# Modulated convolution and recurrent mixing block with routed expert feed-forward

A Trainium2 kernel in Tile, and a series of changes to it. Each change is traced through the code, then its result is given.

The front part normalises and modulates the input, then runs a gated convolution branch, a recurrent branch and two gates; the float32 operands that `mms` multiplies are split into high and low F32R parts, and `tc.keep_in_program_order` fixes the order of its early instructions. The routed part ranks the experts, gathers tokens into slots with one-hot matmuls (`sg`, `hg`), runs seven expert groups through `up` and `down`, and scatters the results back into `xt`. Expert weights arrive in chunks whose tiles cycle through the tags `b8`, `raw`, `wh` and `wl` in the order of the string `PAT`, and each `load(ne)` follows the matmuls that read `ne` chunks. Tokens that exceed an expert's slots are handled by `extra_pair` under nested `tc.If` blocks. Tile's semaphores order the engines, and the slots of a tag are handed out in the order in which the code first writes its tiles.

## The inputs

The reference program's inputs, by name, type and shape:

~~~text
x: float32 [1, 256, 1024]
c: float32 [1, 1024]
ctx: float32 [1, 256, 1024]
c_ctx: float32 [1024]
w_ada: float32 [1, 1024, 6144]
b_ada: float32 [1, 6144]
g_mix: float32 [1, 1024]
w_in: float32 [1, 1024, 6144]
b_in: float32 [1, 6144]
conv_w: float32 [1, 31, 1024]
conv_b: float32 [1, 1024]
ln_g: float32 [1, 1024]
ln_b: float32 [1, 1024]
w_pa: float32 [1, 1024, 1024]
lru_conv_w: float32 [1, 4, 1024]
lru_conv_b: float32 [1, 1024]
w_r_f: float32 [1, 8, 128, 128]
b_r_f: float32 [1, 8, 128]
w_i_f: float32 [1, 8, 128, 128]
b_i_f: float32 [1, 8, 128]
lam_f: float32 [1, 1024]
w_r_b: float32 [1, 8, 128, 128]
b_r_b: float32 [1, 8, 128]
w_i_b: float32 [1, 8, 128, 128]
b_i_b: float32 [1, 8, 128]
lam_b: float32 [1, 1024]
w_pb: float32 [1, 1024, 1024]
w_o: float32 [1, 1024, 1024]
g_ffn: float32 [1, 1024]
w_grp: float32 [1, 1024, 4]
b_grp: float32 [1, 4]
w_er: float32 [1, 1024, 16]
b_er: float32 [1, 16]
w_gate: float32 [1, 16, 1024, 512]
w_up: float32 [1, 16, 1024, 512]
w_down: float32 [1, 16, 512, 1024]
g_final: float32 [1024]
~~~

## The kernel

This version passes the check below. Parts that the changes do not touch are left out, as marked.

~~~python
from contextlib import ExitStack
import concourse.bass as bass
import concourse.tile as tile
from concourse import mybir
from concourse._compat import with_exitstack
F32 = mybir.dt.float32
F32R = mybir.dt.float32r
BF = mybir.dt.bfloat16
I32 = mybir.dt.int32
AF = mybir.ActivationFunctionType
ALU = mybir.AluOpType
AX = mybir.AxisListType
PSUM = bass.MemoryType.PSUM
D = 1024
N = 256
NEXP = 16
FE = 512
EPS = 1e-6
XR0 = 3072
CAP = 64
STATIC = (8, 9, 10, 11)
NB = 15
NT = 7
NR = 4
NE = 8
L1, L2, L3, L4 = 5, 1, 3, 1
RANKS = (2, 4, 0, 8, 6)
LN2 = 0.6931471805599453
LN2_HI = 355.0 / 512.0
@with_exitstack
def hybrid_block(ctx: ExitStack, tc: tile.TileContext, a, out):
    nc = tc.nc
    V, S, P, T = nc.vector, nc.scalar, nc.gpsimd, nc.tensor
    dma, dma2, dma3 = nc.sync.dma_start, nc.scalar.dma_start, nc.gpsimd.dma_start
    in_order = [True]
    def io(ins):
        if in_order[0]:
            tc.keep_in_program_order(ins)
        return ins
    def pool(stack, name, side="left", **kw):
        return stack.enter_context(tc.tile_pool(name=name, bufs=1, side=side, **kw))
    cp = pool(ctx, "const")
    bp = pool(ctx, "big")
    wp = pool(ctx, "weights")
    front = ctx.enter_context(ExitStack())
    fp = pool(front, "front")
    ps = ctx.enter_context(tc.tile_pool(name="ps", bufs=1, space=PSUM))
    def big(shape, dt, name):
        return bp.tile(list(shape), dt, name=name, tag="b8", bufs=NB)
    def tmp(shape, dt=F32, name="t2"):
        return cp.tile(list(shape), dt, name=name, tag="t2", bufs=NT)
    def bank(tag, bufs, shape=(128, 512), dt=F32):
        return ps.tile(list(shape), dt, name=tag, tag=tag, bufs=bufs)
    def accum(i):
        return bank(("acca", "accb")[i % 2], 2)
    def misc(shape=(128, 512), dt=F32):
        return bank("misc", 2, shape, dt)
    def side_bank(shape=(128, 512)):
        return bank("side", 2, shape)
    def raw_tile(shape):
        return wp.tile(list(shape), F32, name="raw", tag="raw", bufs=NR)
    def bcast_rows(ap, n):
        return bass.AP(tensor=ap.tensor, offset=ap.offset, ap=[[0, 128], [1, n]])
    def after(ins, event):
        tc.add_manual_dep(ins.ins, event.ins.name,
                          mybir.DependencyInfo(mybir.DependencyClass.NoSync, mybir.DependencyReason.DATA),
                          reason="prefetch order")
    cc = cp.tile([128, 8, 2], F32, name="cc")
    io(dma(cc[:, :, 0], a["c"][0].rearrange("(p k) -> p k", k=8)))
    io(dma2(cc[:, :, 1], a["c_ctx"].rearrange("(p k) -> p k", k=8)))
    xt = big([128, 2, D], F32, "xt")
    xv = a["x"][0].rearrange("(b p) d -> p b d", p=128)
    io(dma(xt, xv))
    wada = a["w_ada"][0].rearrange("(p k) c -> p k c", k=8)
    jp = tmp([128, 128], I32, name="jp")
    io(P.iota(jp, pattern=[[1, 128]], base=0, channel_multiplier=-1))
    slots0 = cp.tile([128, 129], F32, name="slots0")
    io(P.iota(slots0, pattern=[[1, 129]], base=0, channel_multiplier=0,
           allow_small_or_imprecise_dtypes=True))
    slots = slots0[:, 1:129]
    ident = cp.tile([128, 128], F32, name="ident")
    io(V.tensor_scalar(ident, jp, 0.0, None, op0=ALU.is_equal))
    utri = cp.tile([128, 128], BF, name="utri")
    io(V.tensor_scalar(utri, jp, 0.0, None, op0=ALU.is_gt))
    onesb = cp.tile([128, 128], BF, name="onesb")
    io(V.memset(onesb, 1.0))
    tri4 = cp.tile([128, 4, 4], F32, name="tri4")
    io(V.tensor_tensor(tri4, slots0[:, 0:4, None].to_broadcast([128, 4, 4]),
                       slots0[:, None, 0:4].to_broadcast([128, 4, 4]), op=ALU.is_gt))
    inv = fp.tile([128, 128], F32, name="inv")
    io(V.memset(inv, 1.0 / D))
    bsel = fp.tile([44, 12], F32R, name="bsel")
    io(V.tensor_scalar(bsel, jp[0:44, 0:12], 0.0, None, op0=ALU.is_equal))
    io(V.tensor_scalar(bsel[32:44, :], jp[32:44, 32:44], 0.0, None, op0=ALU.is_equal))
    rsel = fp.tile([128, 4], F32, name="rsel")
    idh = ident.rearrange("p (h i r) -> p h i r", h=2, i=2)
    io(V.tensor_tensor(rsel.rearrange("p (i r) -> p i r", i=2), idh[:, 0, :, 0:2], idh[:, 1, :, 0:2], op=ALU.add))
    bhl = fp.tile([44, 512], F32R, name="bhl")
    io(V.tensor_scalar(bhl, slots0[0:44, 0:1].to_broadcast([44, 512]), 0.0, None, op0=ALU.mult))
    th = cp.tile([128, 8, 2], F32, name="th")
    io(S.activation(th, cc, AF.Tanh, scale=0.5))
    sc = fp.tile([128, 8, 32], F32, name="sc")
    io(V.memset(sc, 0.0))
    io(V.scalar_tensor_tensor(th, th, 1.0, cc, op0=ALU.add, op1=ALU.mult))
    io(V.tensor_scalar(sc[:, :, 0:2], th, 0.5, None, op0=ALU.mult))
    bada = a["b_ada"][0].rearrange("(g j c) -> g j c", j=4, c=512)
    adas = tc.dram_tile([2, 4, 512], F32, name="adas")
    def ada_group(g):
        arow = tmp([128, 512], name="arow")
        brow = tmp([128, 512], name="brow")
        for j in range(4):
            dma(brow[32 * j:32 * j + 1, :], bada[g, j:j + 1])
        pm = misc()
        for k in range(8):
            w = raw_tile([128, 2048])
            dma(w, wada[:, k, 2048 * g:2048 * g + 2048])
            for j in range(4):
                T.matmul(pm[32 * j:32 * j + 1, :], sc[:, k, 0:1], w[:, 512 * j:512 * j + 512],
                         start=(k == 0), stop=(k == 7))
            yield
        for j in range(4):
            o = arow[32 * j:32 * j + 1, :]
            V.tensor_tensor(o, pm[32 * j:32 * j + 1, :], brow[32 * j:32 * j + 1, :], op=ALU.add)
            dma(adas[g - 1, j:j + 1], o)
    side_work = []
    def step():
        while side_work:
            try:
                return next(side_work[0])
            except StopIteration:
                side_work.pop(0)
# ... lines 132 to 134 left out
    rows = big([128, 2, D], F32, "rows")
    VI, NV, small_loads = {}, 0, []
    brows = tmp([12, 512], name="brows")
    rows3 = rows[0:3, 1]
# ... lines 139 to 153 left out
    def some_small(n):
        for dst, src in small_loads[:n]:
            io(dma(dst, src))
        del small_loads[:n]
    def wload(src):
        raw = raw_tile((128, 4, 512))
        io(dma(raw, src))
        return raw
# ... lines 162 to 170 left out
    def wload(src):
        raw = raw_tile((128, 4, 512))
        io(dma(raw, src))
        return raw
    MAGIC = 0x5F3759DF
    def rsqrt(m, shape, alloc, e=V):
        y = alloc(shape, "rsy")
        t = alloc(shape, "rst")
        h = alloc(shape, "rsh")
        io(e.tensor_scalar(y.bitcast(I32), m.bitcast(I32), 1, None, op0=ALU.logical_shift_right))
        io(e.tensor_scalar(y.bitcast(I32), y.bitcast(I32), -1, MAGIC, op0=ALU.mult, op1=ALU.add))
        io(e.tensor_scalar(h, m, -0.5, None, op0=ALU.mult))
        for _ in range(3):
            io(e.tensor_tensor(t, y, y, op=ALU.mult))
            io(e.tensor_tensor(t, t, h, op=ALU.mult))
            io(e.scalar_tensor_tensor(y, t, 1.5, y, op0=ALU.add, op1=ALU.mult))
        return y
    def row_rstd(ssq, name):
        m = cp.tile([128, 2], F32, name=name)
        io(V.tensor_scalar(m, ssq, EPS, None, op0=ALU.add))
        return rsqrt(m, [128, 2], lambda s, n: cp.tile(s, F32, name=name + n))
    xnT = [big([128, 4, 512], F32, f"xnT{i}") for i in range(2)]
    def norm_scaled(si, src):
        xn = big([128, 2, D], F32, "xn")
        ssq = cp.tile([128, 2], F32, name=f"ssq{si}")
        for b in range(2):
            io(S.activation(xn[:, b], src[:, b], AF.Square, scale=1.0 / 32.0, accum_out=ssq[:, b:b + 1]))
        rs = row_rstd(ssq, f"rm{si}")
        for b in range(2):
            io(S.activation(xn[:, b], src[:, b], AF.Copy, scale=rs[:, b:b + 1]))
        return xn
    def norm_turned(si, xn):
        for b in range(2):
            for h in range(2):
                pt = misc((128, 4, 128))
                for q in range(4):
                    t = 4 * h + q
                    io(T.transpose(pt[:, q, :], xn[:, b, 128 * t:128 * t + 128], ident))
                c0 = 256 * si + 128 * b
                io(V.tensor_copy(xnT[h][:, :, c0:c0 + 128], pt))
    xn_x = norm_scaled(1, xt)
    hxh, hxl = [], []
    for i in range(2):
        hxh.append(big([128, 4, 512], F32R, f"hxh{i}"))
        hxl.append(big([128, 4, 512], F32R, f"hxl{i}"))
    v3 = cp.tile([128, 8, 3], F32, name="v3")
    mod = cp.tile([128, 2, 2, 8], F32, name="mod")
    gsc = cp.tile([128, 2, 8], F32, name="gsc")
    def modulate(rr, c0, ts):
        hxs = {}
        for t in ts:
            hxs[t] = tmp([128, 256], name="hxt")
            io(V.tensor_scalar(hxs[t], xnT[t // 4][:, t % 4, c0:c0 + 256], gsc[:, rr, t:t + 1], mod[:, 0, rr, t:t + 1],
                               op0=ALU.mult, op1=ALU.add))
            io(S.activation(hxh[t // 4][:, t % 4, c0:c0 + 256], hxs[t], AF.Copy))
        for t in ts:
            hi, lo = (x[t // 4][:, t % 4, c0:c0 + 256] for x in (hxh, hxl))
            io((V if rr == 0 else P).tensor_tensor(lo, hxs[t], hi.bitcast(F32), op=ALU.subtract))
    def modulation_sums(s4):
        pm = misc((128, 256))
        for k in range(8):
            for i in range(2):
                r = 64 * (k % 2) + 32 * i
                io(T.matmul(pm[r:r + 32, :], sc[:, k], wsc[s4, i][:, k], start=(k < 2), stop=(k > 5)))
        return pm
    def modulation(s4, pm):
# ... lines 237 to 240 left out
        for q in range(2):
            io(T.matmul(pa[:, q].rearrange("p i r -> p (i r)"), arow[:, 128 * q:128 * q + 128], rsel,
                        start=True, stop=True))
        io(V.tensor_tensor(mod[:, :, :, ts], pa.rearrange("p q i r -> p i r q"),
                        v3[:, ts, 1:3].rearrange("p q i -> p i q")[:, :, None].to_broadcast([128, 2, 2, 2]), op=ALU.add))
        io(V.scalar_tensor_tensor(gsc[:, :, ts], mod[:, 1, :, ts], 1.0,
                               v3[:, None, ts, 0].to_broadcast([128, 2, 2]), op0=ALU.add, op1=ALU.mult))
        modulate(0, 256, (2 * s4, 2 * s4 + 1))
    lo_share = [2]
    def wsplit(raw):
        hi = wp.tile([128, 4, 512], F32R, name="wh", tag="wh", bufs=2)
        lo = wp.tile([128, 4, 512], F32R, name="wl", tag="wl", bufs=2)
        for ks in (slice(0, 2), slice(2, 4)):
            io(S.activation(hi[:, ks], raw[:, ks], AF.Copy))
        n = lo_share[0]
        for e, ks in ((V, slice(0, n)), (P, slice(n, 2)), (P, slice(max(n, 2), 4))):
            if ks.stop > ks.start:
                io(e.tensor_tensor(lo[:, ks], raw[:, ks], hi[:, ks].bitcast(F32), op=ALU.subtract))
        return hi, lo
    def mms(ops, start, stop, w=1):
        first, final = {}, {}
        n = [(i, pr) for i in range(len(ops)) for pr in ((0, 0), (0, 1) if w == 0 else (1, 0))] + \
            [(i, (1, 0) if w == 0 else (0, 1)) for i in range(len(ops))]
        for j, (i, pr) in enumerate(n):
            first.setdefault(id(ops[i][0]), j)
            final[id(ops[i][0])] = j
        for j, (i, pr) in enumerate(n):
            o, l, r = ops[i]
            ins = io(T.matmul(o, l[pr[0]], r[pr[1]], start=start and first[id(o)] == j,
                              stop=stop and final[id(o)] == j))
        return ins
    last = [None]
    def add_bias(o, i):
        io(T.matmul(o, bsel[:, i:i + 1].to_broadcast([44, 128]), bhl, start=True, stop=False))
# ... lines 275 to 280 left out
        def part(h):
            return wsplit(wload(wv[:, 4 * h:4 * h + 4, c0:c0 + 512]))
# ... lines 283 to 293 left out
    def cm(t):
        return lambda kk, b: t[:, kk, 128 * b:128 * b + 128]
    def to_cm(src):
        pt = misc((128, 4, 128))
        for q in range(4):
            T.transpose(pt[:, q, :], src[:, 128 * q:128 * q + 128], ident)
        return pt
    zpad = []
    def glu_gate(ov, ou):
        ts = []
        for b in range(2):
            ts.append(tmp([128, 512]))
            io(S.activation(ts[b], ov[b], AF.Tanh, scale=0.5))
            io(V.scalar_tensor_tensor(ts[b], ts[b], 1.0, ou[b], op0=ALU.add, op1=ALU.mult))
        return ts
    def glu(h, ts):
        z = big([128, 4, 4, 94], F32, f"zpad{h}")
        P.memset(z[:, :, :, 0:15], 0.0)
        P.memset(z[:, :, :, 79:94], 0.0)
        for b in range(2):
            S.activation(z[:, :, 2 * b:2 * b + 2, 15:79],
                         to_cm(ts[b]).rearrange("p q (r w) -> p q r w", r=2), AF.Copy, scale=0.5)
        zpad.append(z)
        for q in range(4):
            t = 4 * h + q
            S.activation(yc[:, t].rearrange("p (r w) -> p r w", r=4), z[:, q, :, 0:64], AF.Identity,
                         scale=vec("conv_w", t, 0), bias=vec("conv_b", t))
    def glu_products(c0, h, w):
        mms([(og[c0][b], [x(4 * h + k, b) for x in hx], (w[0][:, k], w[1][:, k]))
             for k in range(4) for b in range(2)], start=False, stop=(h == 1))
    pms = modulation_sums(0)
    pv = side_bank((128, 8, 3))
    for t in range(8):
        io(T.transpose(pv[:, t], rows3[:, 128 * t:128 * t + 128], ident[0:3, 0:3]))
    io(V.tensor_copy(v3, pv))
    io(V.tensor_copy(bhl[0:12, :], brows))
    io(V.tensor_tensor(bhl[32:44, :], brows, bhl[0:12, :].bitcast(F32), op=ALU.subtract))
    norm_turned(1, xn_x)
    og = {c0: [accum(0), accum(1)] for c0 in (1024, 0)}
    for c0 in (1024, 0):
        for b in range(2):
# ... lines 335 to 349 left out
    ct = big([128, 2, D], F32, "ct")
    dma(ct, a["ctx"][0].rearrange("(b p) d -> p b d", p=128))
    cn = norm_scaled(0, ct)
    gs = glu_gate(og[1024], og[0])
    def context_rows():
        norm_turned(0, cn)
        for t in range(0, 8, 2):
            modulate(1, 0, (t, t + 1))
    oy0 = project(hx, win, 2048, 4, between=context_rows)
    in_order[0] = False
    lo_share[0] = 1
    pv = side_bank((128, 8, 64))
    for t in range(8):
        T.transpose(pv[:, t, 0:NV], rows[0:NV, 0, 128 * t:128 * t + 128], ident[0:NV, 0:NV])
    vt = cp.tile([128, 8, NV], F32, name="vt")
    S.activation(vt, pv[:, :, 0:NV], AF.Copy)
    def vec(name, t, off=0):
        i = VI[name] + off
        return vt[:, t, i:i + 1]
    yc = big([128, 8, 256], F32, "yc")
    glu(0, gs)
    def c16(name):
        return cp.tile([128, 8, 2], F32, name=name)
    lam = vt[:, :, VI["lam_f"]:VI["lam_f"] + 2]
    mx, ab, ee, ng, gt, sx, n8, p4 = (c16(n) for n in ("mx", "ab", "ee", "ng", "gt", "sx", "n8", "p4"))
    zz, z2, pol = ng, gt, sx
    V.tensor_scalar(mx, lam, -1.0, 0.0, op0=ALU.mult, op1=ALU.max)
    V.scalar_tensor_tensor(ab, mx, 2.0, lam, op0=ALU.mult, op1=ALU.add)
    V.tensor_scalar(ab, ab, 87.0, None, op0=ALU.min)
    V.memset(sx, 1.0)
    V.memset(ng, 0.0)
    for j in range(6, -1, -1):
# ... lines 382 to 405 left out
    lnh = c16("lnh")
    V.tensor_scalar(lnh, vt[:, :, VI["ln_g"]:VI["ln_g"] + 2], 0.5, None, op0=ALU.mult)
    wex = (a["w_gate"][0], a["w_up"][0], a["w_down"][0])
    PAT = "b" * (L1 + L2 + L3) + "r" * NR + "hlhl" + "b" * L4
    groups = [("s", 0, 2), ("s", 2, 2)] + [("d", r, 4 if r == 8 else 2) for r in RANKS]
    chunks = []
    for g, (_, _, ne) in enumerate(groups):
        for key, kk in ((0, 8), (1, 8), (2, 4)):
            for h in range(2):
                for i in range(ne):
                    chunks.append((g, key, i, h, kk))
    wt = {}
    nxt = [0, 0]
    eps = []
    def chunk_tile(m):
        nxt[1] += 1
        kind = PAT[(nxt[1] - 1) % len(PAT)]
        if kind == "b":
            return big([128, m, 2048 // m], F32, "ew")
        tag, bufs = {"r": ("raw", NR), "h": ("wh", 2), "l": ("wl", 2)}[kind]
        return wp.tile([128, m, 2048 // m], F32, name="ew", tag=tag, bufs=bufs)
    def load_chunk(p, key, i, h, kk, idx=None):
        m = kk // 2
        t = wt[p, key, i, h] = chunk_tile(m)
        if idx is None:
            src = wex[key][STATIC[groups[p][1] + i]].rearrange("(p k) c -> p k c", k=kk)
            return dma(t, src[:, m * h:m * h + m, :])
        return P.indirect_dma_start(out=t.rearrange("p k c -> p (k c)"), out_offset=None,
                                    in_=wex[key].rearrange("e (r k) c -> (e r) (k c)", k=m),
                                    in_offset=bass.IndirectOffsetOnAxis(ap=idx[:, i, h:h + 1], axis=0))
    def next_items():
        pd = eps[0].tile([128, 2, 2], F32, name="pd", tag="pd", bufs=2)
        wd = eps[0].tile([128, 2, 2], F32, name="wd", tag="wd", bufs=2)
        idx = eps[0].tile([128, 2, 2], I32, name="idx", tag="idx", bufs=2)
        for i in range(2):
            m = eps[0].tile([128, 1], F32, name="im", tag="im", bufs=2)
            sel = eps[0].tile([128, 16], F32, name="isel", tag="isel", bufs=2)
            q = eps[0].tile([128, 2, 16], F32, name="iq", tag="iq", bufs=2)
# ... lines 444 to 457 left out
    def load(n, event=None):
        for c in chunks[nxt[0]:nxt[0] + n]:
            kind, r, ne = groups[c[0]]
            ins = load_chunk(*c, idx=None if kind == "s" else idxd[:, r:r + ne])
            if event is not None:
                after(ins, event)
            nxt[0] += 1
    wr = cp.tile([128, 8, 20], F32, name="wr")
    br20 = cp.tile([128, 20], F32, name="br20")
# ... lines 467 to 535 left out
    def gelu_branch(h, oy=None):
        oy = oy or project(hx, win, 2560, 5)
        for b in range(2):
            q2 = tmp([128, 512])
            S.activation(q2, oy[b], AF.Square)
            P.tensor_scalar(q2, q2, 0.044715, 1.0, op0=ALU.mult, op1=ALU.add)
            V.tensor_tensor(q2, q2, oy[b], op=ALU.mult)
            S.activation(q2, q2, AF.Tanh, scale=0.7978845608028654)
            V.scalar_tensor_tensor(q2, q2, 1.0, oy[b], op0=ALU.add, op1=ALU.mult)
            S.activation(gT[:, 4 * h:4 * h + 4, 128 * b:128 * b + 128], to_cm(q2), AF.Copy, scale=0.5)
    tg = {}
    def gate_branch(i, h):
        if i not in tg:
            tg[i] = big([128, 2, D], F32, f"tga{i}")
        og = project(hx, win, 4096 + 1024 * i + 512 * h, 8 + 2 * i + h)
        for b in range(2):
            S.activation(tg[i][:, b, 512 * h:512 * h + 512], og[b], AF.Tanh, scale=0.5)
# ... lines 553 to 593 left out
    for t in range(8):
        V.tensor_tensor(yc[:, t], yc[:, t], ly, op=ALU.mult)
        w2 = tmp([128, 256])
        S.activation(w2, yc[:, t], AF.Identity, scale=lnh[:, t, 0:1], bias=lnh[:, t, 1:2])
        t2 = tmp([128, 256])
        S.activation(t2, w2, AF.Tanh)
        V.scalar_tensor_tensor(t2, t2, 1.0, w2, op0=ALU.add, op1=ALU.mult)
        S.activation(ah[:, t], t2, AF.Copy)
        P.tensor_tensor(al[:, t], t2, ah[:, t].bitcast(F32), op=ALU.subtract)
    lo_share[0] = 2
    mg = big([128, 2, D], F32, "mg")
    for h in range(2):
        hs = slice(512 * h, 512 * h + 512)
        ob = project((cm(mh), cm(ml)), a["w_pb"][0], 512 * h)
        for b in range(2):
            V.scalar_tensor_tensor(mg[:, b, hs], tg[1][:, b, hs], 1.0, ob[b], op0=ALU.add, op1=ALU.mult)
    ev_pb = last[0]
    load(L2, ev_pb)
    gh = big([128, 8, 256], F32R, "gh")
    gl = big([128, 8, 256], F32R, "gl")
    for h in range(2):
        hs = slice(512 * h, 512 * h + 512)
        oa = project((cm(ah), cm(al)), a["w_pa"][0], 512 * h)
        for b in range(2):
            t2 = tmp([128, 512])
            V.scalar_tensor_tensor(t2, tg[0][:, b, hs], 1.0, oa[b], op0=ALU.add, op1=ALU.mult)
            V.tensor_tensor(mg[:, b, hs], mg[:, b, hs], t2, op=ALU.add)
            t3 = tmp([128, 4, 128])
            S.activation(t3, to_cm(mg[:, b, hs]), AF.Copy, scale=0.5)
            sl = (slice(None), slice(4 * h, 4 * h + 4), slice(128 * b, 128 * b + 128))
            S.activation(gh[sl], t3, AF.Copy)
            V.tensor_tensor(gl[sl], t3, gh[sl].bitcast(F32), op=ALU.subtract)
    ev_pa = last[0]
    load(L3, ev_pa)
    adv = adas.rearrange("g j c -> (g j c)")
    rw1 = big([128, 2, D], F32, "rw1")
    rw2 = big([128, 2, D], F32, "rw2")
    gt1, gff, sc2, gs = rw1[:, 0], rw1[:, 1], rw2[:, 0], rw2[:, 1]
    for t, ap in ((gt1, adv[0:1024]), (gff, a["g_ffn"][0]), (sc2, adv[2048:3072])):
        after(dma(t, bcast_rows(ap, D)), ev_pb)
    sh8 = cp.tile([128, 8], F32, name="sh8")
    after(dma(sh8, adv[1024:2048].rearrange("(p k) -> p k", k=8)), ev_pb)
    V.scalar_tensor_tensor(sc2, sc2, 1.0, gff, op0=ALU.add, op1=ALU.mult)
    V.tensor_tensor(gs, gt1, sc2, op=ALU.mult)
    shk = tmp([8, 128], name="shk")
    after(dma(shk, adv[1024:2048].rearrange("(k p) -> k p", p=128)), ev_pb)
    psh = side_bank((128, 8))
    T.transpose(psh, shk, ident[0:8, 0:8])
    shT = cp.tile([128, 8], F32, name="shT")
    V.tensor_copy(shT, psh)
    psr = side_bank((128, 20))
    for k in range(8):
        T.matmul(psr, shT[:, k:k + 1].to_broadcast([128, 128]), wr[:, k], start=(k == 0), stop=(k == 7))
    V.tensor_tensor(br20, br20, psr, op=ALU.add)
    ssq2 = cp.tile([128, 2, 2], F32, name="ssq2")
    xs = big([128, 2, D], F32, "xs")
    for b in range(2):
        P.tensor_tensor(xs[:, b], xt[:, b], sc2, op=ALU.mult)
    xsh = big([128, 2, 8, 128], F32R, "xsh")
    xsl = big([128, 2, 8, 128], F32R, "xsl")
    lg20 = cp.tile([128, 2, 20], F32, name="lg20")
    plg = [None, None]
    for h in range(2):
        hs = slice(512 * h, 512 * h + 512)
        oo = project((cm(gh), cm(gl)), a["w_o"][0], 512 * h, split=True)
        for b in range(2):
            t3 = tmp([128, 512])
            V.tensor_tensor(t3, oo[b], gs[:, hs], op=ALU.mult)
            x_ins = V.tensor_tensor(xs[:, b, hs], xs[:, b, hs], t3, op=ALU.add)
            t2 = tmp([128, 512])
            after(V.tensor_tensor(t2, oo[b], gt1[:, hs], op=ALU.mult), x_ins)
            V.tensor_tensor(xt[:, b, hs], xt[:, b, hs], t2, op=ALU.add)
            xsT = tmp([128, 4, 128], name="xsT")
            S.activation(xsT, to_cm(xs[:, b, hs]), AF.Copy)
            S.activation(t2, xt[:, b, hs], AF.Square, scale=1.0 / 32.0, accum_out=ssq2[:, b, h:h + 1])
            if h == 0:
                plg[b] = side_bank((128, 20))
            for k in range(4 * h, 4 * h + 4):
                T.matmul(plg[b], xsT[:, k % 4], wr[:, k], start=(k == 0), stop=(k == 7))
            xk = xs[:, b, hs].rearrange("t (p k) -> t k p", k=8)
            ps_ = slice(64 * h, 64 * h + 64)
            S.activation(xsh[:, b, :, ps_], xk, AF.Copy)
# ... lines 676 to 678 left out
    eps.append(ep)
    load(NR + 4)
    rp = pool(front, "route", side="right")
    C2 = 2 * CAP
    r2s = []
    for b in range(2):
        ms = cp.tile([128, 1], F32, name=f"ms{b}")
        V.scalar_tensor_tensor(ms, ssq2[:, b, 0:1], EPS, ssq2[:, b, 1:2], op0=ALU.add, op1=ALU.add)
        r2s.append(rsqrt(ms, [128, 1], lambda s, n: cp.tile(s, F32, name=f"r2{b}" + n)))
        V.scalar_tensor_tensor(lg20[:, b], plg[b], r2s[b], br20, op0=ALU.mult, op1=ALU.add)
    def small(shape, name, dt=F32):
        return rp.tile([128] + shape, dt, name=name)
    def onehot(dst, at, n):
        m = at.shape[2]
        for b in range(2):
            V.tensor_tensor(dst[:, b].rearrange("t (e s) -> t e s", s=n),
                            slots[:, None, 0:n].to_broadcast([128, m, n]),
                            at[:, b, :, None].to_broadcast([128, m, n]), op=ALU.is_equal)
    def gather(dst, sg, ns, kb):
        pr = side_bank((128, ns))
        for b in range(2):
            T.matmul(pr, r2s[b].to_broadcast([128, 128]), sg[:, b].bitcast(F32), start=(b == 0), stop=(b == 1))
        rb = tmp([128, ns], name="rb")
        V.tensor_copy(rb, pr)
        for k0 in range(0, 8, kb):
            pt = misc((128, kb, ns))
            for k in range(k0, k0 + kb):
                i = 0
                for b in range(2):
                    for src in (xsh, xsl):
                        T.matmul(pt[:, k - k0], src[:, b, k, :], sg[:, b], start=(i == 0), stop=(i == 3))
                        i += 1
            V.tensor_tensor(dst[:, k0:k0 + kb], pt, rb[:, None].to_broadcast([128, kb, ns]), op=ALU.mult)
            for k in range(k0, k0 + kb):
                S.activation(dst[:, k], dst[:, k], AF.Identity, bias=sh8[:, k:k + 1])
    def gathered(*parts):
        sg = tmp([128, 2, 256], F32R, name="sg")
        c = 0
        for at, n in parts:
            onehot(sg[:, :, c:c + n * at.shape[2]], at, n)
            c += n * at.shape[2]
        hg = big([128, 8, 256], F32, "hg")
        gather(hg, sg, 256, 2)
        return sg, hg
# ... lines 723 to 725 left out
    eq = tmp(s4, name="eq")
    V.tensor_tensor(rk, lv[:, :, None].to_broadcast(s4), lv[:, :, :, None].to_broadcast(s4), op=ALU.is_gt)
    V.tensor_tensor(eq, lv[:, :, None].to_broadcast(s4), lv[:, :, :, None].to_broadcast(s4), op=ALU.is_equal)
    V.tensor_tensor(eq, eq, tri4[:, None].to_broadcast(s4), op=ALU.mult)
    V.tensor_tensor(rk, rk, eq, op=ALU.add)
    place = small([10, 4], "place")
# ... lines 732 to 738 left out
    mskb = small([2, 4, 4], "mskb", BF)
    V.tensor_tensor(mskb, goh[:, :, :, None].to_broadcast(e44), two[:, :, 1:5], op=ALU.mult)
    mk16 = mskb.rearrange("t b g e -> t b (g e)")
    pc = side_bank((128, 3, 16))
    T.matmul(pc[:, 0], utri, mk16[:, 0], start=True, stop=True)
    T.matmul(pc[:, 1], onesb, mk16[:, 0], start=True, stop=False)
    T.matmul(pc[:, 1], utri, mk16[:, 1], start=False, stop=True)
    T.matmul(pc[:, 2], onesb, mk16[:, 0], start=True, stop=False)
    T.matmul(pc[:, 2], onesb, mk16[:, 1], start=False, stop=True)
    pos = ep.tile([128, 2, 16], F32, name="pos")
    V.scalar_tensor_tensor(pos, pc[:, 0:2], 1.0, mk16, op0=ALU.add, op1=ALU.mult)
# ... lines 750 to 774 left out
    w16 = ep.tile([128, 2, 16], F32, name="w16")
    V.tensor_tensor(w16.rearrange("t b (g e) -> t b g e", g=4), sgn, gp[:, :, :, None].to_broadcast(e44), op=ALU.mult)
    iota16 = ep.tile([128, 16], F32, name="iota16")
    P.iota(iota16, pattern=[[1, 16]], base=-16, channel_multiplier=0, allow_small_or_imprecise_dtypes=True)
    row0 = ep.tile([128, 2], F32, name="row0")
    P.iota(row0, pattern=[[1, 2]], base=4096, channel_multiplier=2, allow_small_or_imprecise_dtypes=True)
    def rows12(m):
        return m[:, None].to_broadcast([128, 12, 16])
    nd = small([16], "nd")
    V.scalar_tensor_tensor(nd, iota16, -1.0 / 16, pc[:, 2], op0=ALU.mult, op1=ALU.add)
    V.tensor_scalar(nd[:, STATIC[0]:STATIC[0] + 4], iota16[:, STATIC[0]:STATIC[0] + 4], 1.0 / 16, -1.0,
                    op0=ALU.mult, op1=ALU.add)
    gr = tmp([128, 16, 16], name="gr")
    V.tensor_tensor(gr, nd[:, None].to_broadcast([128, 16, 16]), nd[:, :, None].to_broadcast([128, 16, 16]),
                    op=ALU.is_gt)
    rank = small([16], "rank")
    V.tensor_reduce(rank, gr, op=ALU.add, axis=AX.X)
    sel = tmp([128, 12, 16], name="sel")
    V.tensor_tensor(sel, rows12(rank), slots0[:, 0:12, None].to_broadcast([128, 12, 16]), op=ALU.is_equal)
    sq = tmp([128, 2, 12, 16], name="sq")
    V.tensor_tensor(sq[:, 0], sel, rows12(iota16), op=ALU.mult)
    ids = small([12], "ids")
    V.tensor_reduce(ids, sq[:, 0], op=ALU.add, axis=AX.X)
    idxd = ep.tile([128, 12, 2], I32, name="idxd")
    V.scalar_tensor_tensor(idxd, ids[:, :, None].to_broadcast([128, 12, 2]), 256.0,
                           row0[:, None].to_broadcast([128, 12, 2]), op0=ALU.mult, op1=ALU.add)
    posd = ep.tile([128, 2, 14], F32, name="posd")
    wd12 = ep.tile([128, 2, 12], F32, name="wd12")
    selb = sel[:, None].to_broadcast([128, 2, 12, 16])
    for src, dsts in ((pos, ((posd[:, :, 0:2], 0), (posd[:, :, 4:14], 2))), (w16, ((wd12, 0),))):
        V.tensor_tensor(sq, selb, src[:, :, None].to_broadcast([128, 2, 12, 16]), op=ALU.mult)
        for dst, r in dsts:
            V.tensor_reduce(dst, sq[:, :, r:r + dst.shape[2]], op=ALU.add, axis=AX.X)
    V.tensor_scalar(posd[:, :, 2:4], posd[:, :, 0:2], -float(CAP), None, op0=ALU.add)
    done = small([16], "done")
# ... lines 810 to 815 left out
    rem = ep.tile([128, 16], F32, name="rem")
    V.tensor_tensor(rem, pc[:, 2], done, op=ALU.subtract)
    posl = ep.tile([128, 2, 16], F32, name="posl")
    V.tensor_tensor(posl, pos, done[:, None].to_broadcast([128, 2, 16]), op=ALU.subtract)
    more = small([3, 16], "more")
    for j in range(3):
        V.tensor_scalar(more[:, j], rem, float(CAP * j), None, op0=ALU.is_gt)
    cf = small([1], "cf")
    V.tensor_reduce(cf, more.rearrange("t j e -> t (j e)"), op=ALU.add, axis=AX.X)
    cint = ep.tile([128, 1], I32, name="cint")
    V.tensor_copy(cint, cf)
    front.close()
    gg = big([128, 2, D], F32, "gg")
    dma3(gg[:, 0], bcast_rows(adv[3072:4096], D))
    dma3(gg[:, 1], bcast_rows(a["g_final"], D))
    load(L4)
    def count(i):
        return nc.values_load(cint[0:1, i:i + 1], min_val=0, max_val=N)
    def to_slots(st, sg):
        pst = misc((128, 2, 128))
        for b in range(2):
            T.transpose(pst[:, b, :], sg[:, b].bitcast(F32), ident)
        V.tensor_copy(st, pst)
    def swiglu(t1, ac, g, u, n):
        S.activation(t1[:n], g, AF.Tanh, scale=0.5)
        V.scalar_tensor_tensor(t1[:n], t1[:n], 1.0, g, op0=ALU.add, op1=ALU.mult)
        V.tensor_tensor(ac[:n].rearrange("s k p -> s p k"), t1[:n].rearrange("s (p k) -> s p k", k=4),
                        u.rearrange("s (p k) -> s p k", k=4), op=ALU.mult)
    def scatter(od, st, ws):
        for c in range(2):
            cs = slice(512 * c, 512 * c + 512)
            yv = tmp([128, 512], name="yv")
            yh, yl = (tmp([128, 512], F32R, name=n) for n in ("yh", "yl"))
            V.scalar_tensor_tensor(yv, od[c], ws, gg[:, 0, cs], op0=ALU.mult, op1=ALU.mult)
            S.activation(yh, yv, AF.Copy)
            V.tensor_tensor(yl, yv, yh.bitcast(F32), op=ALU.subtract)
            for b in range(2):
                po = side_bank()
                T.matmul(po, st[:, b, :], yh, start=True, stop=False)
                T.matmul(po, st[:, b, :], yl, start=False, stop=True)
                V.tensor_tensor(xt[:, b, cs], xt[:, b, cs], po, op=ALU.add)
    def up(p, ne, key, sls):
        o = [accum(j) for j in range(len(sls))]
        n = 128 // ne
        for k in range(8):
            for j, sl in enumerate(sls):
                for i in range(ne):
                    T.matmul(o[j][n * i:n * i + n, :], sl(i, k), wt[p, key, i, k // 4][:, k % 4, :],
                             start=(k == 0), stop=(k == 7))
            if k % 4 == 3 and p < 8:
                load(ne)
        return o
    def down(p, ne, at, final=True):
        od = [accum(1), accum(1)]
        n = 128 // ne
        for k in range(4):
            for c in range(2):
                for i in range(ne):
                    T.matmul(od[c][n * i:n * i + n, :], at[:, k, n * i:n * i + n],
                             wt[p, 2, i, k // 2][:, k % 2, 512 * c:512 * c + 512], start=(k == 0), stop=(k == 3))
            if k % 2 and final and p < 8:
                load(ne)
        return od
    def turned(ac, n):
        pt = misc((128, 4, 128))
        for q in range(4):
            T.transpose(pt[:, q, :n], ac[:n, q, :], ident[:n, :n])
        return pt[:, :, :n]
    def slot_weights(sg, w):
        ne = w.shape[2]
        n = 128 // ne
        ws = eps[0].tile([128, 1], F32, name="ws", tag="ws", bufs=3)
        pw = side_bank((128, ne))
        for b in range(2):
            T.matmul(pw, sg[:, b].bitcast(F32), w[:, b], start=(b == 0), stop=(b == 1))
        for i in range(ne):
            V.tensor_copy(ws[n * i:n * i + n], pw[n * i:n * i + n, i:i + 1])
        return ws
    def run(p, ne, sls):
        acs = []
        for og, ou in zip(up(p, ne, 0, sls), up(p, ne, 1, sls)):
            t1, ac = tmp([128, 512], name="t1"), tmp([128, 4, 128], name="ac")
            swiglu(t1, ac, og, ou, 128)
            acs.append(ac)
        return acs
    def finish(p, ne, ac, sg, ws, final=True):
        at = tmp([128, 4, 128], name="at")
        S.activation(at, turned(ac, 128), AF.Copy)
        st = tmp([128, 2, 128], F32R, name="st")
        to_slots(st, sg)
        scatter(down(p, ne, at, final), st, ws)
    def columns(hg, e0, step, n):
        return lambda i, k: hg[:, k, e0 + step * i:e0 + step * i + n]
    def extra_pair():
        pd, wd, idx = next_items()
        sg, hg = gathered((pd, C2))
        s2 = tmp([128, 2, 2, CAP], F32R, name="s2")
        V.tensor_copy(s2, sg.rearrange("t b (i s) -> t b i s", i=2)[:, :, :, 0:CAP].bitcast(F32))
        s2 = s2.rearrange("t b i s -> t b (i s)")
        ws = slot_weights(s2, wd)
        for c in chunks[:12]:
            load_chunk(8, *c[1:], idx=idx)
        finish(8, 2, run(8, 2, [columns(hg, 0, C2, CAP)])[0], s2, ws)
    def group(p, parts):
        kind, r, ne = groups[p]
        w = (wst if kind == "s" else wd12)[:, :, r:r + ne]
        acs = run(p, ne, [columns(hg, c, 128 // ne, 128 // ne) for _, hg, c in parts])
        def rest():
            for j, (sg, _, c) in enumerate(parts):
                sl = sg[:, :, c:c + 128]
                finish(p, ne, acs[j], sl, slot_weights(sl, w), j == len(parts) - 1)
        return rest
    wst = w16[:, :, STATIC[0]:STATIC[0] + 4]
# ... lines 929 to 933 left out
    made = {"s": qs}
    def parts_of(p):
        kind, r, _ = groups[p]
        key, c = slot_of[kind, r]
        if key not in made:
            made[key] = gathered(*places[key])
        return [(*made[key], x) for x in ((0, C2) if (kind, r) == ("d", 0) else (c,))]
    parts = parts_of(0)
    for p in range(len(groups)):
        then = group(p, parts)
        if p + 1 < len(groups):
            parts = parts_of(p + 1)
        then()
    with tc.If(count(0) > 0):
        extra_pair()
        with tc.If(count(0) > 2):
            extra_pair()
            with tc.If(count(0) > 4):
                extra_pair()
                with tc.If(count(0) > 6):
                    extra_pair()
    ssq3 = cp.tile([128, 2, 2], F32, name="ssq3")
    for b in range(2):
        for h in range(2):
            t2 = tmp([128, 512])
            S.activation(t2, xt[:, b, 512 * h:512 * h + 512], AF.Square, scale=1.0 / 32.0,
                         accum_out=ssq3[:, b, h:h + 1])
    ms3 = cp.tile([128, 2], F32, name="ms3")
    V.tensor_tensor(ms3, ssq3[:, :, 0], ssq3[:, :, 1], op=ALU.add)
    r3 = row_rstd(ms3, "r3")
    ov_ = out[0].rearrange("(b p) d -> p b d", p=128)
    for b in range(2):
        for h in range(2):
            hs = slice(512 * h, 512 * h + 512)
            t2 = tmp([128, 512])
            V.scalar_tensor_tensor(t2, xt[:, b, hs], r3[:, b:b + 1], gg[:, 1, hs], op0=ALU.mult, op1=ALU.mult)
            (dma if h else dma2)(ov_[:, b, hs], t2)
_INS = ["x", "c", "ctx", "c_ctx", "w_ada", "b_ada", "g_mix", "w_in", "b_in", "conv_w", "conv_b", "ln_g", "ln_b",
        "w_pa", "lru_conv_w", "lru_conv_b", "w_r_f", "b_r_f", "w_i_f", "b_i_f", "lam_f", "w_r_b", "b_r_b",
        "w_i_b", "b_i_b", "lam_b", "w_pb", "w_o", "g_ffn", "w_grp", "b_grp", "w_er", "b_er", "w_gate", "w_up",
        "w_down", "g_final"]
def kernel(**inputs):
    import numpy as _np
    import concourse.bacc as _bacc
    from concourse.bass_utils import run_bass_kernel_spmd as _run
    nc = _bacc.Bacc("TRN2", target_bir_lowering=False, num_devices=1)
    arrays, aps = {}, {}
    for name in _INS:
        v = _np.ascontiguousarray(inputs[name])
        arrays[f"in_{name}_dram"] = v
        aps[name] = nc.dram_tensor(f"in_{name}_dram", v.shape, mybir.dt.from_np(v.dtype), kind="ExternalInput").ap()
    out = nc.dram_tensor("out_0_dram", (1, N, D), F32, kind="ExternalOutput").ap()
    with tile.TileContext(nc, schedule_with_timeline_sim=True) as tc:
        hybrid_block(tc, aps, out)
    r = _run(nc, [arrays], core_ids=[0])
    return r.results[0]["out_0_dram"]
~~~

## The check

Each version is built for the chip and then run in the instruction-level simulator with its race detector on. The run must end, and the outputs must be finite and agree with the reference within bounds. A version can fail by a data race (a PSUM bank conflict among them), a semaphore race, a deadlock, NaN or inf, wrong values, a read of memory that it has not written, or a refusal by the build. The simulator fills memory that was never written with NaN and refuses most reads of bytes that still belong to an earlier tile. Tile gives a tile its slot at its first write; tiles of one tag take their slots in the order in which the code first writes them, while other ready work may be reordered; a deadlock over slots is found when the kernel is built.

## Change 1, to the kernel above

~~~diff
--- before.py
+++ after.py
@@ -20,10 +20,11 @@
 CAP = 64
 STATIC = (8, 9, 10, 11)
 NB = 15
-NT = 7
-NR = 4
+NT = 8
+NS = 3
+NR = 3
 NE = 8
-L1, L2, L3, L4 = 5, 1, 3, 1
+L1, L2, L3, L4 = 5, 1, 3, 2
 RANKS = (2, 4, 0, 8, 6)
 LN2 = 0.6931471805599453
 LN2_HI = 355.0 / 512.0
@@ -47,6 +48,8 @@
     ps = ctx.enter_context(tc.tile_pool(name="ps", bufs=1, space=PSUM))
     def big(shape, dt, name):
         return bp.tile(list(shape), dt, name=name, tag="b8", bufs=NB)
+    def half(shape, dt=F32, name="t1"):
+        return cp.tile(list(shape), dt, name=name, tag="t1", bufs=NS)
     def tmp(shape, dt=F32, name="t2"):
         return cp.tile(list(shape), dt, name=name, tag="t2", bufs=NT)
     def bank(tag, bufs, shape=(128, 512), dt=F32):
@@ -65,7 +68,7 @@
         tc.add_manual_dep(ins.ins, event.ins.name,
                           mybir.DependencyInfo(mybir.DependencyClass.NoSync, mybir.DependencyReason.DATA),
                           reason="prefetch order")
-    cc = cp.tile([128, 8, 2], F32, name="cc")
+    cc = fp.tile([128, 8, 2], F32, name="cc")
     io(dma(cc[:, :, 0], a["c"][0].rearrange("(p k) -> p k", k=8)))
     io(dma2(cc[:, :, 1], a["c_ctx"].rearrange("(p k) -> p k", k=8)))
     xt = big([128, 2, D], F32, "xt")
@@ -95,9 +98,9 @@
     rsel = fp.tile([128, 4], F32, name="rsel")
     idh = ident.rearrange("p (h i r) -> p h i r", h=2, i=2)
     io(V.tensor_tensor(rsel.rearrange("p (i r) -> p i r", i=2), idh[:, 0, :, 0:2], idh[:, 1, :, 0:2], op=ALU.add))
-    bhl = fp.tile([44, 512], F32R, name="bhl")
+    bhl = tmp([44, 512], F32R, name="bhl")
     io(V.tensor_scalar(bhl, slots0[0:44, 0:1].to_broadcast([44, 512]), 0.0, None, op0=ALU.mult))
-    th = cp.tile([128, 8, 2], F32, name="th")
+    th = fp.tile([128, 8, 2], F32, name="th")
     io(S.activation(th, cc, AF.Tanh, scale=0.5))
     sc = fp.tile([128, 8, 32], F32, name="sc")
     io(V.memset(sc, 0.0))
@@ -213,9 +216,9 @@
     for i in range(2):
         hxh.append(big([128, 4, 512], F32R, f"hxh{i}"))
         hxl.append(big([128, 4, 512], F32R, f"hxl{i}"))
-    v3 = cp.tile([128, 8, 3], F32, name="v3")
-    mod = cp.tile([128, 2, 2, 8], F32, name="mod")
-    gsc = cp.tile([128, 2, 8], F32, name="gsc")
+    v3 = fp.tile([128, 8, 3], F32, name="v3")
+    mod = fp.tile([128, 2, 2, 8], F32, name="mod")
+    gsc = fp.tile([128, 2, 8], F32, name="gsc")
     def modulate(rr, c0, ts):
         hxs = {}
         for t in ts:
@@ -361,7 +364,7 @@
     pv = side_bank((128, 8, 64))
     for t in range(8):
         T.transpose(pv[:, t, 0:NV], rows[0:NV, 0, 128 * t:128 * t + 128], ident[0:NV, 0:NV])
-    vt = cp.tile([128, 8, NV], F32, name="vt")
+    vt = fp.tile([128, 8, NV], F32, name="vt")
     S.activation(vt, pv[:, :, 0:NV], AF.Copy)
     def vec(name, t, off=0):
         i = VI[name] + off
@@ -369,7 +372,7 @@
     yc = big([128, 8, 256], F32, "yc")
     glu(0, gs)
     def c16(name):
-        return cp.tile([128, 8, 2], F32, name=name)
+        return fp.tile([128, 8, 2], F32, name=name)
     lam = vt[:, :, VI["lam_f"]:VI["lam_f"] + 2]
     mx, ab, ee, ng, gt, sx, n8, p4 = (c16(n) for n in ("mx", "ab", "ee", "ng", "gt", "sx", "n8", "p4"))
     zz, z2, pol = ng, gt, sx
@@ -631,6 +634,10 @@
     gt1, gff, sc2, gs = rw1[:, 0], rw1[:, 1], rw2[:, 0], rw2[:, 1]
     for t, ap in ((gt1, adv[0:1024]), (gff, a["g_ffn"][0]), (sc2, adv[2048:3072])):
         after(dma(t, bcast_rows(ap, D)), ev_pb)
+    gf8 = cp.tile([8, 128], F32, name="gf8")
+    after(dma(gf8, a["g_final"].rearrange("(k c) -> k c", c=128)), ev_pb)
+    gt2 = cp.tile([128, D], F32, name="gt2")
+    after(dma(gt2, bcast_rows(adv[3072:4096], D)), ev_pb)
     sh8 = cp.tile([128, 8], F32, name="sh8")
     after(dma(sh8, adv[1024:2048].rearrange("(p k) -> p k", k=8)), ev_pb)
     V.scalar_tensor_tensor(sc2, sc2, 1.0, gff, op0=ALU.add, op1=ALU.mult)
@@ -846,7 +853,7 @@
             cs = slice(512 * c, 512 * c + 512)
             yv = tmp([128, 512], name="yv")
             yh, yl = (tmp([128, 512], F32R, name=n) for n in ("yh", "yl"))
-            V.scalar_tensor_tensor(yv, od[c], ws, gg[:, 0, cs], op0=ALU.mult, op1=ALU.mult)
+            V.scalar_tensor_tensor(yv, od[c], ws, gt2[:, cs], op0=ALU.mult, op1=ALU.mult)
             S.activation(yh, yv, AF.Copy)
             V.tensor_tensor(yl, yv, yh.bitcast(F32), op=ALU.subtract)
             for b in range(2):
@@ -901,7 +908,7 @@
     def finish(p, ne, ac, sg, ws, final=True):
         at = tmp([128, 4, 128], name="at")
         S.activation(at, turned(ac, 128), AF.Copy)
-        st = tmp([128, 2, 128], F32R, name="st")
+        st = half([128, 2, 128], F32R, name="st")
         to_slots(st, sg)
         scatter(down(p, ne, at, final), st, ws)
     def columns(hg, e0, step, n):
@@ -913,6 +920,7 @@
         V.tensor_copy(s2, sg.rearrange("t b (i s) -> t b i s", i=2)[:, :, :, 0:CAP].bitcast(F32))
         s2 = s2.rearrange("t b i s -> t b (i s)")
         ws = slot_weights(s2, wd)
+        nxt[1] = L1 + L2 + L3
         for c in chunks[:12]:
             load_chunk(8, *c[1:], idx=idx)
         finish(8, 2, run(8, 2, [columns(hg, 0, C2, CAP)])[0], s2, ws)
@@ -941,9 +949,14 @@
     parts = parts_of(0)
     for p in range(len(groups)):
         then = group(p, parts)
-        if p + 1 < len(groups):
+        if p + 1 == len(groups):
+            then()
+        elif len(parts) == 1:
             parts = parts_of(p + 1)
-        then()
+            then()
+        else:
+            then()
+            parts = parts_of(p + 1)
     with tc.If(count(0) > 0):
         extra_pair()
         with tc.If(count(0) > 2):
@@ -952,6 +965,10 @@
                 extra_pair()
                 with tc.If(count(0) > 6):
                     extra_pair()
+    gfin = [accum(1) for _ in range(2)]
+    for k in range(8):
+        T.matmul(gfin[k // 4][:, 128 * (k % 4):128 * (k % 4) + 128], ident[0:8, k:k + 1].to_broadcast([8, 128]), gf8,
+                 start=True, stop=True)
     ssq3 = cp.tile([128, 2, 2], F32, name="ssq3")
     for b in range(2):
         for h in range(2):
@@ -966,7 +983,7 @@
         for h in range(2):
             hs = slice(512 * h, 512 * h + 512)
             t2 = tmp([128, 512])
-            V.scalar_tensor_tensor(t2, xt[:, b, hs], r3[:, b:b + 1], gg[:, 1, hs], op0=ALU.mult, op1=ALU.mult)
+            V.scalar_tensor_tensor(t2, xt[:, b, hs], r3[:, b:b + 1], gfin[h], op0=ALU.mult, op1=ALU.mult)
             (dma if h else dma2)(ov_[:, b, hs], t2)
 _INS = ["x", "c", "ctx", "c_ctx", "w_ada", "b_ada", "g_mix", "w_in", "b_in", "conv_w", "conv_b", "ln_g", "ln_b",
         "w_pa", "lru_conv_w", "lru_conv_b", "w_r_f", "b_r_f", "w_i_f", "b_i_f", "lam_f", "w_r_b", "b_r_b",
~~~

The change moves small tiles to `fp`, puts `bhl` in tag `t2` and `st` in a new tag `t1`, resizes the slot counts, runs `then()` ahead of the next gather in the two-part group, and broadcasts `g_final` through PSUM. Two things are to be checked: whether every tile moved to `fp` has its last reader before `front.close()`, and whether the slots of `t2`, `raw` and `b8` suffice in the order of first writes.

`cc` and `th` feed `sc`, and `v3` feeds `mod` and `gsc`, which `modulate` reads up to the call in `context_rows`. `vt` is read through `vec` and into `lam` and `lnh`, and `lnh` scales `w2` in the loop that writes `ah`. All these lines stand above `front.close()`, and no printed line below it names another `c16` tile. The routed code below it reads `gt2`, `gf8`, `r2s`, `sh8` and `ident`, which are `cp` tiles.

`bhl` takes one of eight `t2` slots, which leaves seven, the count of the kernel above, and `st` has left the tag. In `part`, a `raw` tile from `wload` is read out by the `wsplit` around the call, and `PAT` has three "r" for `NR = 3`. The chunks ahead number 5 + 1 + 3 + 7 + 2 = 18, one whole `PAT` with eleven "b". With `xt`, `xsh`, `xsl` and one `hg`, `b8` holds fifteen. `gg` has lost its readers, so its slot returns after two loads. In `extra_pair` the reset starts at `PAT[9]`: three "r", two "h", two "l" and five "b".

Verdict: it passes the check.

Result: the version passed the check.

## Change 2, on top of change 1

~~~diff
--- before.py
+++ after.py
@@ -705,7 +705,7 @@
         pr = side_bank((128, ns))
         for b in range(2):
             T.matmul(pr, r2s[b].to_broadcast([128, 128]), sg[:, b].bitcast(F32), start=(b == 0), stop=(b == 1))
-        rb = tmp([128, ns], name="rb")
+        rb = half([128, ns], name="rb")
         V.tensor_copy(rb, pr)
         for k0 in range(0, 8, kb):
             pt = misc((128, kb, ns))
@@ -832,9 +832,6 @@
     cint = ep.tile([128, 1], I32, name="cint")
     V.tensor_copy(cint, cf)
     front.close()
-    gg = big([128, 2, D], F32, "gg")
-    dma3(gg[:, 0], bcast_rows(adv[3072:4096], D))
-    dma3(gg[:, 1], bcast_rows(a["g_final"], D))
     load(L4)
     def count(i):
         return nc.values_load(cint[0:1, i:i + 1], min_val=0, max_val=N)
@@ -920,7 +917,6 @@
         V.tensor_copy(s2, sg.rearrange("t b (i s) -> t b i s", i=2)[:, :, :, 0:CAP].bitcast(F32))
         s2 = s2.rearrange("t b i s -> t b (i s)")
         ws = slot_weights(s2, wd)
-        nxt[1] = L1 + L2 + L3
         for c in chunks[:12]:
             load_chunk(8, *c[1:], idx=idx)
         finish(8, 2, run(8, 2, [columns(hg, 0, C2, CAP)])[0], s2, ws)
@@ -949,14 +945,9 @@
     parts = parts_of(0)
     for p in range(len(groups)):
         then = group(p, parts)
-        if p + 1 == len(groups):
-            then()
-        elif len(parts) == 1:
+        if p + 1 < len(groups):
             parts = parts_of(p + 1)
-            then()
-        else:
-            then()
-            parts = parts_of(p + 1)
+        then()
     with tc.If(count(0) > 0):
         extra_pair()
         with tc.If(count(0) > 2):
~~~

The change moves `rb` to tag `t1`, drops `gg` and the reset of `nxt[1]`, and makes every next `parts_of` precede `then()`. Two things are to be checked: whether the eight `t2` slots hold the two-part group's live tiles along with the next group's `sg`, and whether `extra_pair` finds a free slot for each chunk wherever `nxt[1]` stands in `PAT`.

In the group `("d", 0, 2)` both parts share one `sg`, and `run` leaves two `ac` tiles. `parts_of(p + 1)` then writes the next `sg`, and the first `finish` writes `at`, `yv`, `yh` and `yl`. That makes eight `t2` tiles, one per slot, with nothing released; `st` and `rb` are in `t1`. The second pass of `scatter` takes over slots whose readers stand above it: the first `ac` was read by `turned`, and `at` by `down`. The next `hg` finds eleven "b" chunks with `xt`, `xsh` and `xsl` in `b8`, and becomes the fifteenth, since `gg` is gone.

`chunks` has 6 × 12 + 24 = 96 entries, all read by `up` and `down` before the first `tc.If`, so `nxt[1]` stands at 96. `PAT` has 18 letters: eleven "b", three "r", two "h" and two "l". Twelve consecutive chunks meet no position twice, so no start needs more than three `raw`, two `wh`, two `wl` and eleven `b8` slots. Eleven with `xt`, `xsh`, `xsl` and `hg` are fifteen. A pair reads its chunks before the next pair loads.

Verdict: it passes the check.

Result: the version passed the check.

## Change 3, to the kernel above

~~~diff
--- before.py
+++ after.py
@@ -20,10 +20,11 @@
 CAP = 64
 STATIC = (8, 9, 10, 11)
 NB = 15
-NT = 7
+NT = 6
+NS = 2
 NR = 4
 NE = 8
-L1, L2, L3, L4 = 5, 1, 3, 1
+L1, L2, L3, L4 = 5, 1, 3, 2
 RANKS = (2, 4, 0, 8, 6)
 LN2 = 0.6931471805599453
 LN2_HI = 355.0 / 512.0
~~~

The change lowers `NT` from seven to six, raises `L4` from one to two, and defines an unused `NS`. Two things are to be checked: whether six `t2` slots cover the tiles live together when `parts_of(p + 1)` runs before `then()`, and whether the fifteen `b8` slots admit the chunk order of the longer `PAT` while `gg` is held.

When group 1 finishes, `t2` holds the next `sg`, `st`, `yv`, `yh` and `yl`; the group's own `sg`, `rb`, `ac` and `at` have been read by then. Six slots cover these, and `NS` sizes nothing.

`PAT` now has 9 + 4 + 4 + 2 = 19 letters, eleven of them "b". The loads ahead also number 5 + 1 + 3 + 8 + 2 = 19, and each `load(ne)` follows the reads of `ne` chunks, so one whole `PAT` stays outstanding. After group 1's two `up` calls, 12 + 8 = 20 chunks are read, and chunks 20 to 38 hold eleven `b8` slots. `xt`, `xsh`, `xsl` and `gg` hold the other four.

`made` starts with the static key only, so `parts_of(2)` gathers a new `hg`, which finds no slot. Chunks 20 to 23 are released by `down` in `then()`; the rest serve groups 2 and 3, which need this gather first. `down` needs `at`, and `at` needs the `misc` tile of `turned`. Both `misc` banks hold `pt` tiles of the gather, whose only reader writes `hg`; its third `pt` queues ahead of `turned`. The circle is closed.

Verdict: it deadlocks.

Result: the version deadlocked.

~~~text
DeadlockException: Deadlock detected!
Tile ew_3579 (needed by I-3582, InstDMACopy from kernel.py::434) is waiting for a slot of tag 'raw' of pool 'weights' (bufs=4); all of that tag's slots are held by ew_3281, ew_3293, ew_3297, ew_3338.
Tile ew_3636 (needed by I-3639, InstDMACopy from kernel.py::434) is waiting for a slot of tag 'wh' of pool 'weights' (bufs=2); all of that tag's slots are held by ew_3342, ew_3358.
Tile ew_3640 (needed by I-3643, InstDMACopy from kernel.py::434) is waiting for a slot of tag 'wl' of pool 'weights' (bufs=2); all of that tag's slots are held by ew_3354, ew_3371.
[cut]
~~~

## Change 4, on top of change 1

This one passes the check and is taken as given; a later change starts from it.

~~~diff
--- before.py
+++ after.py
@@ -20,9 +20,8 @@
 CAP = 64
 STATIC = (8, 9, 10, 11)
 NB = 15
-NT = 8
-NS = 3
-NR = 3
+NT = 6
+NR = 4
 NE = 8
 L1, L2, L3, L4 = 5, 1, 3, 2
 RANKS = (2, 4, 0, 8, 6)
@@ -48,8 +47,6 @@
     ps = ctx.enter_context(tc.tile_pool(name="ps", bufs=1, space=PSUM))
     def big(shape, dt, name):
         return bp.tile(list(shape), dt, name=name, tag="b8", bufs=NB)
-    def half(shape, dt=F32, name="t1"):
-        return cp.tile(list(shape), dt, name=name, tag="t1", bufs=NS)
     def tmp(shape, dt=F32, name="t2"):
         return cp.tile(list(shape), dt, name=name, tag="t2", bufs=NT)
     def bank(tag, bufs, shape=(128, 512), dt=F32):
@@ -832,9 +829,6 @@
     cint = ep.tile([128, 1], I32, name="cint")
     V.tensor_copy(cint, cf)
     front.close()
-    gg = big([128, 2, D], F32, "gg")
-    dma3(gg[:, 0], bcast_rows(adv[3072:4096], D))
-    dma3(gg[:, 1], bcast_rows(a["g_final"], D))
     load(L4)
     def count(i):
         return nc.values_load(cint[0:1, i:i + 1], min_val=0, max_val=N)
@@ -908,7 +902,7 @@
     def finish(p, ne, ac, sg, ws, final=True):
         at = tmp([128, 4, 128], name="at")
         S.activation(at, turned(ac, 128), AF.Copy)
-        st = half([128, 2, 128], F32R, name="st")
+        st = tmp([128, 2, 128], F32R, name="st")
         to_slots(st, sg)
         scatter(down(p, ne, at, final), st, ws)
     def columns(hg, e0, step, n):
@@ -949,6 +943,9 @@
     parts = parts_of(0)
     for p in range(len(groups)):
         then = group(p, parts)
+        if p + 1 == len(groups):
+            gfin = big([128, D], F32, "gfin")
+            dma(gfin, bcast_rows(a["g_final"], D))
         if p + 1 == len(groups):
             then()
         elif len(parts) == 1:
~~~

## Change 5, on top of change 1

~~~diff
--- before.py
+++ after.py
@@ -705,7 +705,7 @@
         pr = side_bank((128, ns))
         for b in range(2):
             T.matmul(pr, r2s[b].to_broadcast([128, 128]), sg[:, b].bitcast(F32), start=(b == 0), stop=(b == 1))
-        rb = tmp([128, ns], name="rb")
+        rb = half([128, ns], name="rb")
         V.tensor_copy(rb, pr)
         for k0 in range(0, 8, kb):
             pt = misc((128, kb, ns))
@@ -832,9 +832,6 @@
     cint = ep.tile([128, 1], I32, name="cint")
     V.tensor_copy(cint, cf)
     front.close()
-    gg = big([128, 2, D], F32, "gg")
-    dma3(gg[:, 0], bcast_rows(adv[3072:4096], D))
-    dma3(gg[:, 1], bcast_rows(a["g_final"], D))
     load(L4)
     def count(i):
         return nc.values_load(cint[0:1, i:i + 1], min_val=0, max_val=N)
~~~

The change moves `rb` from tag `t2` to tag `t1` and removes the tile `gg` with its two loads. Two things are to be checked: whether `rb` and `st` can share the three `t1` slots in their order of first writes, and whether every value once taken from `gg` now comes from `gt2` or `gfin`.

`rb` is [128, 256] in F32 and `st` is [128, 2, 128] in F32R, so each fills 1 KiB. One `gather` writes one `rb` and reads it in four runs of the `V.tensor_tensor` line into `dst`. One `finish` writes one `st` in `to_slots` and reads it in the eight matmuls of `scatter`. No other `t1` tile is first written inside either span, so whenever the code first writes a `t1` tile, all readers of the earlier ones stand above it. One slot would already close no circle; three let work run ahead.

`gg[:, 0]` held `adv[3072:4096]`; `gt2` loads the same row through `bcast_rows`, and `scatter` reads `gt2[:, cs]`. `gg[:, 1]` held `g_final`; row k of `gf8` holds its channels from 128k, and the matmul with `ident[0:8, k:k + 1]` copies that row to all partitions, into column block `k % 4` of `gfin[k // 4]`. The Trainium skill's PSUM page says that a starting matmul clears bits and not data, so four blocks share a bank intact. The last loop reads `gfin[h]`. The removed tile has no reader left.

Verdict: it passes the check.

Result: the version passed the check.

## Change 6, on top of change 4

~~~diff
--- before.py
+++ after.py
@@ -914,7 +914,6 @@
         V.tensor_copy(s2, sg.rearrange("t b (i s) -> t b i s", i=2)[:, :, :, 0:CAP].bitcast(F32))
         s2 = s2.rearrange("t b i s -> t b (i s)")
         ws = slot_weights(s2, wd)
-        nxt[1] = L1 + L2 + L3
         for c in chunks[:12]:
             load_chunk(8, *c[1:], idx=idx)
         finish(8, 2, run(8, 2, [columns(hg, 0, C2, CAP)])[0], s2, ws)
@@ -946,14 +945,9 @@
         if p + 1 == len(groups):
             gfin = big([128, D], F32, "gfin")
             dma(gfin, bcast_rows(a["g_final"], D))
-        if p + 1 == len(groups):
-            then()
-        elif len(parts) == 1:
+        if p + 1 < len(groups):
             parts = parts_of(p + 1)
-            then()
-        else:
-            then()
-            parts = parts_of(p + 1)
+        then()
     with tc.If(count(0) > 0):
         extra_pair()
         with tc.If(count(0) > 2):
~~~

The change removes the reset of `nxt[1]` in `extra_pair` and makes every next `parts_of` precede `then()`. Two things are to be checked: whether `extra_pair` gets a free slot for each chunk from wherever `nxt[1]` stands in `PAT`, and whether six `t2` slots hold the two-part group's `acs` and `sg` tiles along with the next group's `sg` and `rb`.

`extra_pair` loads twelve chunks, and `nxt[1]` stands at 96 when the groups have read all of theirs. `PAT` has 19 letters: eleven "b", four "r", two "h" and two "l". Twelve consecutive chunks meet no position twice, so any start needs at most four `raw`, two `wh`, two `wl` and eleven `b8` slots. With `xt`, `xsh`, `xsl` and `hg` that is fifteen. The gather ahead of `then()` meets the same count, since 5 + 1 + 3 + 8 + 2 = 19 chunks stay ahead and the old `hg` has been read by both `up` calls. The `b8` tile `gfin` is written by one load, and its name is rebound to PSUM banks before it is read, so its slot returns.

In the two-part group, `rb` is read out by its gather, the first `ac` by `turned` and `at` by `down`. When `yl` is due, `t2` holds `sg`, the next `sg`, the second `ac`, `st`, `yv` and `yh`: six. The second `ac` is read only by the transposes of the second `turned`. They need a `misc` bank, and both are free, since `at` and `st` were copied out of them. These transposes are ready while `yl` waits, so that slot is released and `yl` takes it. `yv`, `yh` and `yl` then hand their slots to the next pass.

Verdict: it passes the check.

Result: the version passed the check.
